# A change to a kernel

A Trainium2 kernel in Tile. Each change is traced through the code before it is run; then its result is given, and at the end why.

## The inputs

From the reference program:

~~~python
D_MODEL = 1024
BATCH = 1
SEQ = 128
DEPTH = 2
DEC_BATCH = 1
DEC_SEQ = 1024
PAST_LEN = 128
GRID_W = 64
RWKV_HEAD = 64
N_RWKV = 4
D_RWKV = N_RWKV * RWKV_HEAD
LORA_W = 64
LORA_A = 64
GN_EPS = 64e-5
MLA_HEADS = 8
MLA_NOPE = 64
MLA_ROPE = 32
MLA_V = 64
D_MLA = MLA_HEADS * MLA_V
Q_RANK = 256
KV_RANK = 128
ROPE_BASE = 10000.0
ROPE_PAIRS_AXIS = MLA_ROPE // 4
SOFTMAX_SCALE = (MLA_NOPE + MLA_ROPE) ** -0.5
Q_BLOCK = 128
LRU_BLOCKS = 4
LRU_BLOCK = 64
D_LRU = LRU_BLOCKS * LRU_BLOCK
CONV_W = 4
CONV_LEFT = 2
LRU_C = 8.0
IN_SIZES = (D_RWKV, D_RWKV, D_RWKV, D_RWKV, Q_RANK, KV_RANK, MLA_ROPE, D_MLA, D_LRU, D_LRU)
D_IN = sum(IN_SIZES)
D_MIX = D_RWKV + D_MLA + D_LRU
ALPHA = (2 * DEPTH) ** 0.25
OUT_INIT = (8 * DEPTH) ** -0.25
LN_EPS = 1e-5
kernel_name = "hybrid_rwkv7_mla_rglru_diffusion_step"
~~~

The reference program's inputs, by name, type and shape:

~~~text
x_prompt: float32 [1, 128, 1024]
x_sample: float32 [1, 1024, 1024]
state_rwkv: float32 [1, 2, 2, 4, 64, 64]
cache_mla_ckv: float32 [1, 2, 128, 128]
cache_mla_krope: float32 [1, 2, 128, 32]
state_lru: float32 [1, 2, 2, 256]
c: float32 [1, 1024]
c_ctx: float32 [1024]
w_mod: float32 [2, 1024, 3072]
b_mod: float32 [2, 3072]
w_in: float32 [2, 1024, 2464]
rw_w0: float32 [2, 2, 256]
rw_w1: float32 [2, 2, 1024, 64]
rw_w2: float32 [2, 2, 64, 256]
rw_a0: float32 [2, 2, 256]
rw_a1: float32 [2, 2, 1024, 64]
rw_a2: float32 [2, 2, 64, 256]
rw_kk: float32 [2, 256]
rw_ka: float32 [2, 256]
rw_rk: float32 [2, 4, 64]
rw_lnx_g: float32 [2, 256]
rw_lnx_b: float32 [2, 256]
mla_qnorm: float32 [2, 256]
mla_wuq: float32 [2, 256, 768]
mla_kvnorm: float32 [2, 128]
mla_wukv: float32 [2, 128, 1024]
lru_conv_w: float32 [2, 4, 256]
lru_conv_b: float32 [2, 256]
lru_wa: float32 [2, 2, 4, 64, 64]
lru_ba: float32 [2, 2, 256]
lru_wx: float32 [2, 2, 4, 64, 64]
lru_bx: float32 [2, 2, 256]
lru_lambda: float32 [2, 2, 256]
w_out: float32 [2, 1024, 1024]
ln_g: float32 [2, 1024]
ln_b: float32 [2, 1024]
~~~

## The kernel

This version passes the check below. Parts that the changes do not touch are left out, as marked.

~~~python
import math
from contextlib import ExitStack
import numpy as np
import concourse.bass as bass
import concourse.tile as tile
from concourse import bass_utils, mybir
from concourse._compat import with_exitstack
F32 = mybir.dt.float32
F32R = mybir.dt.float32r
AF = mybir.ActivationFunctionType
ALU = mybir.AluOpType
AX = mybir.AxisListType
ADD, SUB, MUL, POW, MAX = ALU.add, ALU.subtract, ALU.mult, ALU.pow, ALU.max
L = 2
# ... lines 15 to 17 left out
NT = NS + NP
NTILE = NT // 128
KT = D // 128
BLK = 384
NBLK = NT // BLK
NCH = NT // 64
H = 8
ALPHA = (2 * L) ** 0.25
LN_EPS = 1e-5
RMS_EPS = 1e-6
GN_EPS = 64e-5
SM_SCALE = 96 ** -0.5
LWS = -0.5 * math.exp(-0.5)
# ... lines 31 to 36 stand in the diff
V_CW, V_CB, V_BA, V_BX, V_LAM, V_H0, NV = 41, 49, 51, 55, 59, 63, 67
C_ID, C_MASK, C_RST, C_SEL, C_HALF, C_KCOS, C_KSIN, C_OM, C_BM, NC_ = 0, 128, 384, 640, 642, 644, 788, 932, 940, 944
FT_LW, FT_LA, FT_K, FT_R, FT_G, FT_XL, FT_GL, FT_GM, NFT = 0, 1, 2, 4, 6, 8, 10, 12, 16
@with_exitstack
def hybrid_kernel(ctx: ExitStack, tc: tile.TileContext, x_in, cT_in, kc_in, rope_in, vec_in,
                  bgate_in, lnx_in, lngb_in, kvrow_in, wmod_in, wft_in, wtk_in, w2_in, wuq_in,
                  wukv_in, lruw_in, wout_in, st_in, ckvc_in, krc_in,
                  x_out, st_out, ckv_out, kr_out, lru_out, dbg=None, layers=L):
    nc = tc.nc
    dbg = dbg or {}
    PS = bass.MemoryType.PSUM
    cp = ctx.enter_context(tc.tile_pool(name="cp", bufs=1))
    sb = ctx.enter_context(tc.tile_pool(name="sb", bufs=1))
    dr = ctx.enter_context(tc.tile_pool(name="dr", bufs=1, space=bass.MemoryType.DRAM))
    pp = ctx.enter_context(tc.tile_pool(name="pp", bufs=1, space=PS))
    BUFS = {"t": 10, "rw2": 8, "q": 6, "pe": 4, "ls": 2, "ep": 2, "kp": 5, "mxb": 1, "sm": 6, "smr": 2, "abz": 2}
    WORDS = {"t": 3072, "rw2": 516, "ep": 256}
    uid = [0]
    def T(tag, shape, dt=F32, bufs=None):
        uid[0] += 1
        return sb.tile(shape, dt, name=f"{tag}_{uid[0]}", tag=tag, bufs=bufs or BUFS[tag])
    def shaped(v, shape):
        names = "abcdefg"[:len(shape) - 1]
        if len(names) == 1:
            return v
        return v.rearrange(f"p ({' '.join(names)}) -> p {' '.join(names)}", **dict(zip(names[:-1], shape[1:-1])))
    def W(tag, shape, dt=F32):
        n = int(np.prod(shape[1:]))
        return shaped(T(tag, [128, WORDS.get(tag, 512)], dt)[: shape[0], :n], shape)
    def cut(t, at, shape):
        return shaped(t[: shape[0], at:at + int(np.prod(shape[1:]))], shape)
    PB = {"a": 2, "b": 2, "pv": 1, "cx": 1, "rw": 2}
    def P(tag="a"):
        uid[0] += 1
        return pp.tile([128, 512], F32, name=f"ps_{tag}_{uid[0]}", tag=tag, bufs=PB[tag])
    dma = nc.sync.dma_start
    mm = nc.tensor.matmul
    act = nc.scalar.activation
    vtt, vts, vstt = nc.vector.tensor_tensor, nc.vector.tensor_scalar, nc.vector.scalar_tensor_tensor
    gtt = nc.gpsimd.tensor_tensor
# ... lines 77 to 81 left out
    ident = kc[:, C_ID:C_ID + 128]
    mask = kc[:, C_MASK:C_MASK + 256].rearrange("p (d c) -> p d c", d=2)
    rst = kc[:, C_RST:C_RST + 256]
# ... lines 85 to 106 left out
    def dram(shape, name, bufs=1):
        uid[0] += 1
        return dr.tile(shape, F32, name=f"{name}_{uid[0]}", tag=name, bufs=bufs)
# ... lines 110 to 130 left out
    def adaln(l, ada, n0, n1, tag, half_=None, pt=None):
# ... lines 132 to 169 left out
    def norm_x(l, i):
        st = T("sm", [128, 16])
# ... lines 172 to 178 left out
    def norm_u(l, modT, i, tag="rw2"):
        s = 0 if i < NS // 128 else 1
        for hf, xt in enumerate(xs_[l, i]):
            ps = P("rw")
            for j in range(4):
                nc.tensor.transpose(ps[:, 128 * j:128 * j + 128], xt[:, 128 * j:128 * j + 128], ident)
            uf = W(tag, [128, 4, 128])
            for j in range(4):
                k = 4 * hf + j
                act(uf[:, j, :], ps[:, 128 * j:128 * j + 128], AF.Identity, bias=modT[:, k, s:s + 1], scale=modT[:, 8 + k, s:s + 1])
# ... lines 189 to 195 left out
    for l in range(layers):
        last = l == L - 1
        vec, modT, gate_row = ada
        def vc(base, i=0, n=1):
            return vec[:, base + i:base + i + n]
        hv = sb.tile([128, 24], F32, name=f"hv{l}", tag="hv", bufs=2)
        nc.vector.tensor_scalar(hv[:, 0:8], vec[:, V_W0:V_W0 + 8], 0.5, None, op0=MUL)
        nc.vector.tensor_scalar(hv[:, 8:16], vec[:, V_BA:V_BA + 8], 0.5, None, op0=MUL)
        nc.vector.tensor_scalar(hv[:, 16:18], vec[:, V_KA:V_KA + 2], 0.5, None, op0=MUL)
        kah = hv[:, 16:18]
        omk = hv[:, 18:20]
        nc.vector.tensor_scalar(omk, kah, -1.0, 1.0, op0=MUL, op1=ADD)
        sp = sb.tile([128, 24], F32, name=f"sp{l}", tag="sp", bufs=2)
# ... lines 209 to 211 left out
        vtt(y_, lam, p_, op=ALU.min)
        act(y_, y_, AF.Exp)
        nc.vector.tensor_scalar(z_, y_, 2.0, None, op0=ADD)
        nc.vector.reciprocal(z_, z_)
        vtt(z_, z_, y_, op=MUL)
        vtt(z2, z_, z_, op=MUL)
        nc.vector.memset(m4sp, 1.0 / 17.0)
        for n_ in (15, 13, 11, 9, 7, 5, 3, 1):
            vtt(m4sp, m4sp, z2, op=MUL)
            nc.vector.tensor_scalar(m4sp, m4sp, 1.0 / n_, None, op0=ADD)
        vtt(m4sp, m4sp, z_, op=MUL)
        nc.vector.tensor_scalar(p_, p_, 0.0, -4.0, op0=MAX, op1=MUL)
        vstt(m4sp, m4sp, -8.0, p_, MUL, ADD)
        Ub = {}
        def make_u(i):
            b, bt = divmod(i, 3)
            if b not in Ub:
                Ub[b] = W("t", [128, KT, BLK], F32R), W("t", [128, KT, BLK], F32R)
            cs = slice(128 * bt, 128 * bt + 128)
            for hf, uf in enumerate(ufs[l, i] if (l, i) in ufs else norm_u(l, modT, i)):
# ... lines 232 to 245 stand in the diff
        ckvl = sb.tile([128, 1280], F32R, name=f"ckvl{l}", tag="ckvl", bufs=1)
        kvrow = sb.tile([128, 128], F32, name=f"kvrow{l}", tag="kvrow", bufs=1)
        dma(kvrow, kvrow_in[l:l + 1].to_broadcast([128, 128]))
        raw = W("ls", [128, 128])
        dma(raw, ckvc_in[l])
        nc.scalar.copy(ckvh[:, 0:128], raw)
        vtt(ckvl[:, 0:128], raw, ckvh[:, 0:128], op=SUB)
        def u_tile(i):
            h_, l_ = Ub[i // 3]
            cs = slice(128 * (i % 3), 128 * (i % 3) + 128)
            return [(h_[:, k, cs], l_[:, k, cs], wh[:, k, :], wl[:, k, :]) for k in range(KT)]
        krT_d = dram([32, NKS + 128], "krT_d")
        make_u(ORDER[0])
        for n_, i in enumerate(ORDER):
            for j in ORDER[n_ + 2:n_ + 3]:
                load_x(l, j)
            for j in ORDER[n_ + 1:n_ + 2]:
                make_u(j)
            for j in ORDER[n_ + 2:n_ + 3]:
                norm_x(l, j)
            if n_ == CQ_AT:
                w1 = W("t", [128, KT, 384], F32R), W("t", [128, KT, 384], F32R)
                load_split(*w1, wtk_in[l, :, :, 288:672])
            ps = P("a")
            ts_ = slice(128 * i, 128 * i + 128)
            mm3(ps[:, :288], u_tile(i))
            vt = W("pe", [128, 288])
            nc.scalar.copy(vt, ps[:, :288])
            dma(v_d[ts_].rearrange("t e f c -> t (e f c)"), vt[:, 0:256])
            kr = vt[:, 256:288]
            if i == NTILE - 1:
                dma(kr_out[l], kr)
            kx = kr.rearrange("p (j e) -> p j e", e=2)
            tr = W("ls", [128, 6, 16])
            ko = W("ep", [128, 16, 2])
            vtt(tr[:, 0], kx[:, :, 0], kcos[:, i], op=MUL)
            vtt(tr[:, 1], kx[:, :, 1], ksin[:, i], op=MUL)
            vtt(tr[:, 2], kx[:, :, 0], ksin[:, i], op=MUL)
            vtt(tr[:, 3], kx[:, :, 1], kcos[:, i], op=MUL)
            vtt(ko[:, :, 0], tr[:, 0], tr[:, 1], op=SUB)
            vtt(ko[:, :, 1], tr[:, 2], tr[:, 3], op=ADD)
            pt = P("b")
            nc.tensor.transpose(pt[:32, :128], ko.rearrange("p a b -> p (a b)"), ident)
            kT = W("ls", [32, 128])
            nc.scalar.copy(kT, pt[:32, :128])
            dma(krT_d[:, 128 + 128 * i:256 + 128 * i], kT)
        wh, wl = w1
        wq_t = [T("t", [128, 3072], F32R) for _ in range(2)]
# ... lines 294 to 303 left out
        def queries(b, g):
# ... lines 305 to 314 left out
            else:
# ... lines 316 to 319 left out
                t1, t2 = W("pe", [128, BLK]), W("pe", [128, BLK])
# ... lines 321 to 357 left out
        def lru_conv(f, c0, n, tag):
# ... lines 359 to 368 left out
            for j in range(1, 4):
                vstt(xc, xp[:, j:j + n], vc(V_CW, 2 * j + f), xc, MUL, ADD)
            return xc
        def lru_piece(f, p):
            n = NP if p == 2 else 512
            if p == 0:
                lw_ = W("q", [128, 4, 128])
                dma(lw_, lruw_in[l, f])
                lru[f] = dict(w=lw_, xc=[lru_conv(f, 512 * j, 512, "q") for j in range(2)])
            st = lru[f]
            lw_ = st["w"]
            xcs = [lru_conv(f, NS, NP, "rw2")] * 2 if p == 2 else [st["xc"][p], st["xc"][1 - p]]
            ab = []
            for e in range(2):
                ci = 2 * e + f
                xc = xcs[e]
                pr, pi = P("cx"), P("rw")
                mm(pr[:, :n], lhsT=lw_[:, e, :], rhs=xc, start=True, stop=True)
                mm(pi[:, :n], lhsT=lw_[:, 2 + e, :], rhs=xc, start=True, stop=True)
                tr, a_, q_ = W("rw2", [128, n]), W("rw2", [128, n]), W("rw2", [128, n])
                b_ = W("q" if p == 0 else "rw2", [128, n])
                act(tr, pr[:, :n], AF.Tanh, bias=hv[:, 8 + ci:9 + ci], scale=0.5)
                act(a_, tr, AF.Exp, bias=m4sp[:, ci:ci + 1], scale=m4sp[:, ci:ci + 1])
                act(tr, tr, AF.Tanh, bias=m4sp[:, ci:ci + 1], scale=m4sp[:, ci:ci + 1])
                gtt(q_, a_, a_, op=MUL)
                vstt(q_, q_, 1.0, tr, ADD, MUL)
                act(tr, pi[:, :n], AF.Tanh, bias=hv[:, 12 + ci:13 + ci], scale=0.5)
                vstt(b_, tr, 1.0, xc, ADD, MUL)
                ab.append((a_, b_, q_))
            for a_, b_, q_ in ab:
                act(q_, q_, AF.Sqrt, scale=-0.25)
            for e, (a_, b_, q_) in enumerate(ab):
                ci = 2 * e + f
                vtt(b_, b_, q_, op=MUL)
                h0 = 0.0 if p == 2 else vc(V_H0, ci) if p == 0 else st["h"][e][:, 511:512] if e == 0 else st["h"][e][:, 0:1]
                av, bv = (a_, b_) if e == 0 else (a_[:, ::-1], b_[:, ::-1])
                nc.vector.tensor_tensor_scan(bv, av, bv, h0, op0=MUL, op1=ADD)
            h = [b_ for _, b_, _ in ab]
            if p == 0:
                st["h"] = h
                return
            if p == 2:
                nc.vector.tensor_copy(lru_fin[:, f:f + 1], h[0][:, n - 1:n])
                nc.vector.tensor_copy(lru_fin[:, 2 + f:3 + f], h[1][:, 0:1])
            for c0, hf, hb in ((NS, h[0], h[1]),) if p == 2 else ((0, st["h"][0], h[1]), (512, h[0], st["h"][1])):
                gl = W("rw2", [128, n])
                dma(gl, gate_d[2 + f, :, c0:c0 + n])
                vtt(hf, hf, hb, op=ADD)
# ... lines 417 to 429 stand in the diff
            if n_ % 3 == 0:
                nt_ = min(3, NFT - n_)
                wh, wl = W("t", [128, KT, 384], F32R), W("t", [128, KT, 384], F32R)
                for q_ in range(nt_):
                    load_split(wh[:, :, 128 * q_:128 * q_ + 128], wl[:, :, 128 * q_:128 * q_ + 128], wft_in[l, order[n_ + q_]])
            o = 128 * (n_ % 3)
# ... lines 436 to 452 stand in the diff
                        i = 3 * j + q_
                        mm(ssk[:, 4 * i + 2 * f:4 * i + 2 * f + 2], lhsT=sq[:, 128 * q_:128 * q_ + 128], rhs=half, start=True, stop=True)
# ... lines 455 to 463 stand in the diff
                        mm(bps[:, 4 * i + 2 * f:4 * i + 2 * f + 2], lhsT=rk[:, 128 * q_:128 * q_ + 128], rhs=half, start=True, stop=True)
                elif FT_XL <= t < FT_XL + 2:
                    nc.scalar.copy(e, ps)
                    dma(xl_d[t - FT_XL, :, bs], e)
                else:
                    gi = t - FT_G if t < FT_XL else (t - FT_GL + 2)
                    act(e, ps, AF.Tanh, scale=0.5)
                    vstt(e, e, 1.0, ps, ADD, MUL)
                    dma(gate_d[gi, :, bs], e)
            if t == FT_R + 1:
                bt_ = T("smr", [128, 2, NTILE, 2])
                nc.vector.tensor_scalar(bt_.rearrange("p e i f -> p (i f) e"), bps[:, :36].rearrange("p (a e) -> p a e", e=2), 0.5, None, op0=MUL)
                for eo in range(2):
                    for q_ in range(2):
                        dma(bon[64 * eo:64 * eo + 64, q_::2, :], bt_[64 * q_:64 * q_ + 64, eo])
                inv = T("smr", [128, 36])
                nc.vector.tensor_scalar(inv, ssk[:, :36], 1e-24, None, op0=MAX)
                gtt(inv, inv, nhalf.to_broadcast([128, 36]), op=POW)
                pt = P("rw")
# ... lines 483 to 506 stand in the diff
        wk = [W("kp", [128, 512], F32R) for _ in range(2)]
        wv = [W("q", [128, 512], F32R) for _ in range(2)]
        for j, (wh_, wl_) in enumerate((wk, wv)):
            raw = W("ls", [128, 512])
            dma(raw, wukv_in[l, :, 512 * j:512 * j + 512])
            nc.scalar.copy(wh_, raw)
            vtt(wl_, raw, wh_, op=SUB)
        wk_h, wk_l = wk
        Vp = W("kp", [128, 512])
        V0, V1 = W("t", [128, 6, 512]), T("t", [128, 3072])
        ktT = [T("t", [128, 3072]) for _ in range(2)]
        kt = [shaped(t_[:, 0:2 * NKS].bitcast(F32R), [128, 2, NKS]) for t_ in ktT]
        def val(i):
            return V0[:, i, :] if i < 6 else V1[:, 512 * (i - 6):512 * (i - 5)] if i < 9 else Vp
        for i in range(10):
            ps = P("a")
            ks = slice(128 * i, 128 * i + 128)
            mm3(ps, [(ckvh[:, ks], ckvl[:, ks], wv[0], wv[1])])
            (nc.vector.tensor_copy if i % 2 else nc.scalar.copy)(val(i), ps)
        ktp = [t_[:, 2 * NKS:2 * NKS + 512].bitcast(F32R) for t_ in ktT]
        one = W("ls", [128, 512])
        nc.vector.memset(one[96:100], 1.0)
        ktz = [(k_[:, e], NKS) for k_ in kt for e in range(2)] + [(k_, 512) for k_ in ktp]
        for n_, (k_, n) in enumerate(ktz):
            nc.gpsimd.memset(k_[96:128, 0:n].bitcast(F32), 0.0)
            if n_ % 2 == 0:
                for o in range(0, n, 384):
                    m = min(384, n - o)
                    nc.gpsimd.tensor_copy(k_[96:100, o:o + m], one[96:100, :m])
        for o, n, src in ((0, 128, krc_in[l]), (128, 512, krT_d[:, 128:640]), (640, 512, krT_d[:, 640:1152]), (NKS, 128, krT_d[:, NKS:NKS + 128])):
            raw = W("pe", [128, 512])
            dma(raw[64:96, :n], src)
            for b in range(2):
                if o < NKS:
                    dh, dl, rr = kt[b][64:96, 0, o:o + n], kt[b][64:96, 1, o:o + n], raw[64:96, :n]
                else:
                    dh, dl = (k_[64:96, 256 * b:256 * b + 256].rearrange("p (h t) -> p h t", h=2) for k_ in ktp)
# ... lines 544 to 551 stand in the diff
        nc.vector.tensor_scalar(lnx, lnx, 0.5, None, op0=MUL)
        N_d = dram([2, 4, 2, 65, 64], "N_d")
        sets = [T("t", [128, 3072]) for _ in range(3)]
        s3, s4, s5 = (T("t", [128, 3072]) for _ in range(3))
        wsets = []
        for i in range(3):
# ... lines 558 to 568 stand in the diff
        U_ = cut(s5, 1792, [128, 16, 16])
        X = cut(s5, 2048, [128, 16, 16])
        XO = cut(s5, 2304, [128, 16, 16])
        Bdc = cut(s5, 2560, [128, 2, 8, 16])
        tmp = s5[:, 2816:2880]
        fl3 = lambda t: t.rearrange("p a b c -> p (a b c)")
# ... lines 575 to 646 stand in the diff
            for eo in range(2):
# ... lines 648 to 659 stand in the diff
                R_ = slice(64 * eo, 64 * eo + 64)
                dst = N_d[0, 0, eo, 0:64, :]
                dma(bass.AP(tensor=dst.tensor, offset=dst.offset, ap=[[64, 64], [2 * 4160, 8], [1, 64]]),
                    abz[R_].rearrange("p d s f t -> p (d s f) t"))
            for d in range(2):
                for eo in range(2):
                    R_ = slice(64 * eo, 64 * eo + 64)
                    gtt(Of[R_, d].rearrange("p a (b c) -> p a b c", b=4), abz[R_, d].rearrange("p s f (b c) -> p (s f) b c", b=4),
                        omask[R_, d, None, :, None].to_broadcast([64, 4, 4, 16]), op=MUL)
            for d in range(2):
                src = N_d[d, 0, 0, 0:1, 0:1]
                dma(U_[96 * d:96 * d + 32], bass.AP(tensor=src.tensor, offset=src.offset, ap=[[1040, 32], [64, 16], [1, 16]]))
# ... lines 672 to 674 left out
            for t in range(15, 0, -1):
                n = 16 - t
                tv = tmp[0:64, 0:t * n].rearrange("p (a b) -> p a b", a=t)
                vtt(tv, U_[0:64, 0:t, t:t + 1].to_broadcast([64, t, n]), X[0:64, t:t + 1, t:16].to_broadcast([64, t, n]), op=MUL)
                vtt(X[0:64, 0:t, t:16], X[0:64, 0:t, t:16], tv, op=ADD)
            nc.scalar.copy(XO[0:32], X[0:32])
            nc.vector.tensor_copy(flat(XO)[32:64], flat(X)[32:64, ::-1])
            nc.scalar.copy(XO[64:96], X[0:32].rearrange("p a b -> p b a"))
            nc.vector.tensor_copy(XO[96:128], X[32:64, ::-1, ::-1].rearrange("p a b -> p b a"))
            X_d = dram([2, 2, 4, 2, 64, 16], "X_d", 2)
            dma(X_d.rearrange("o d a e i j -> (o d a e i j)").rearrange("(p x) -> p x", p=128), flat(XO))
            for eo in range(2):
                dma(Bdc[64 * eo:64 * eo + 64], X_d[:, :, :, eo].rearrange("o d a i j -> i o (d a) j"))
            for o, t_, ttt in ((1, BdT, vtt), (0, Bd, gtt)):
                ttt(t_.rearrange("p d a (b j) -> p (d a) b j", b=4), Bdc[:, o, :, None, :].to_broadcast([128, 8, 4, 16]),
                    bmask[:, None, :, None].to_broadcast([128, 8, 4, 16]), op=MUL)
            def product(lhsT, rhs):
                ps = P("rw")
                pv_ = ps.rearrange("p (d a t) -> p d a t", d=2, a=4)
                for d in range(2):
                    for a in range(4):
                        for eo in range(2):
                            R_ = slice(64 * eo, 64 * eo + 64)
                            mm(pv_[R_, d, a], lhsT=lhsT[R_, d, a], rhs=rhs[R_, d, a], start=True, stop=True)
                return pv_
            nc.scalar.copy(HT, product(Of, BdT))
            Y1, Y2 = Of, BdT
            vtt(fl3(Y1), fl3(product(HT, Bd)), fl3(Bd), op=ADD)
            vtt(fl3(Y2), fl3(product(HT, Y1)), fl3(Bd), op=ADD)
            vtt(tt.rearrange("p d s f t -> p (d s f t)"), fl3(product(HT, Y2)), fl3(Bd), op=ADD)
        half_ = lambda eo: slice(64 * eo, 64 * eo + 64)
        def load_v(w, s, sv):
            f_, b_ = w["fc"][s], w["bc"][s]
            lo, hi = min(f_, b_), max(f_, b_)
            for eo in range(2):
                src = v_d[64 * lo:64 * lo + 1, eo]
                dma(sv[half_(1 - eo), eo].rearrange("p d f v -> p d (f v)"),
                    bass.AP(tensor=src.tensor, offset=src.offset, ap=[[256, 64], [64 * 256 * (hi - lo), 2], [1, 128]]))
            return w, s, sv if f_ < b_ else sv[:, :, ::-1]
        def set_state(st, ST):
            sv = st[2]
            nc.scalar.copy(sv[0:64, 0], ST[0:64])
            nc.scalar.copy(sv[64:128, 1], ST[64:128])
# ... lines 718 to 724 stand in the diff
            at = (s, 1 - s)
            v4 = lambda t: t.rearrange("p (d f v) -> p d f v", d=2, f=2)
            pR, pY = v4(pX[:, 0:256]), v4(pX[:, 256:512])
            if s:
                pR, pY = pY, pR
# ... lines 730 to 741 stand in the diff
                for eo in range(2):
                    h_ = half_(eo)
                    mm(pS[h_, d, f, :], lhsT=tt[h_, d, at[d], f, :], rhs=rs[h_, d, f, :], start=True, stop=True)
            nc.vector.tensor_copy(sv[0:64, 0], pS[0:64])
            nc.scalar.copy(sv[64:128, 1], pS[64:128])
            for d, f in units:
                for eo in range(2):
# ... lines 749 to 755 stand in the diff
                for eo in range(2):
                    h_ = half_(eo)
                    mm(pR[h_, d, f, :], lhsT=abr[h_, d, at[d], f, :], rhs=sv[h_, eo, d, f, :], start=True, stop=True)
            vtt(ys, pR, ys, op=ADD)
            dst = yr_d[0, w["fc"][s], 0:1, 0:1]
            dma(bass.AP(tensor=dst.tensor, offset=dst.offset, ap=[[128, 128], [128 * 128 * (NCH + w["bc"][s] - w["fc"][s]), 2], [1, 128]]),
                ys.rearrange("p d f v -> p d (f v)"))
            return SN
        def group_norm(c0, n):
            g = 2 * n
            y, y1 = W("rw2", [128, n, 128]), W("rw2", [128, n, 128])
            dma(y, yr_d[0, c0:c0 + n].rearrange("c p f -> p c f"))
            dma(y1, yr_d[1, c0:c0 + n].rearrange("c p f -> p c f"))
            vtt(y, y, y1, op=ADD)
            st = T("gst", [128, 8, 6], bufs=1)
            mv = T("gmv", [128, 8, 2], bufs=1)
            rs = T("smr", [128, 16])
            yv = y.rearrange("p c (f v) -> p (c f) v", f=2)
            for i_ in range(g):
                nc.vector.bn_stats(st[:, i_], yv[:, i_])
            for i_ in range(g):
                nc.vector.bn_aggr(mv[:, i_], st[:, i_:i_ + 1])
            rsqrt(rs[:, 0:g], mv[:, 0:g, 1], g, GN_EPS, "smr")
            for i_ in range(g):
                vts(yv[:, i_], yv[:, i_], mv[:, i_, 0:1], rs[:, i_:i_ + 1], op0=SUB, op1=MUL)
            y4 = y.rearrange("p c (f v) -> p c f v", f=2)
            vtt(y4, y4, lnx[:, 0, None].to_broadcast([128, n, 2, 64]), op=MUL)
            gtt(y4, y4, lnx[:, 1, None].to_broadcast([128, n, 2, 64]), op=ADD)
            vt = W("rw2", [128, n, 128])
# ... lines 785 to 787 left out
            gtt(vt8, vt8, bon[:, c0:c0 + n].rearrange("p c f -> p (c f)")[:, :, None].to_broadcast([128, g, 64]), op=MUL)
            vtt(yv, yv, vt8, op=ADD)
            for f in range(2):
                pt = P("rw")
                ptv = pt.rearrange("p (c e t) -> p c e t", c=4, e=2)
                for c in range(n):
                    nc.tensor.transpose(pt[0:64, 128 * c:128 * c + 128], y4[:, c, f], ident)
                gt = W("rw2", [128, n, 64])
                dma(gt.rearrange("p c t -> p (c t)"), gate_d[f, :, 64 * c0:64 * (c0 + n)])
                for eo in range(2):
                    R_ = slice(64 * eo, 64 * eo + 64)
                    vtt(gt[R_], ptv[0:64, 0:n, eo], gt[R_], op=MUL)
# ... lines 800 to 802 left out
        STp = new_state()
        nc.vector.memset(STp, 0.0)
        STs = new_state()
        dma(STs, st_in[l])
# ... lines 807 to 809 left out
        steps = {0: load_v(wsets[0], 0, svs[0])}
        set_state(steps[0], STp)
        invert(wsets[0])
        prep(1)
        for i in range(9):
            for s in range(2):
                q = 2 * i + s
                nxt = None
# ... lines 818 to 829 stand in the diff
                invert(wsets[(i + 1) % 3])
            if i == 6:
                group_norm(16, 2)
                group_norm(4, 4)
                group_norm(8, 4)
            if i == 7:
                group_norm(2, 2)
                group_norm(12, 2)
        if dbg.get("stop") == "rwkv":
            continue
        def keys(h):
            b = h % 2
            hs = slice(64 * h, 64 * h + 64)
            for o in range(0, NKS, 384):
                ps = P("a")
                mm3(ps[0:64, :384], [(wk_h[:, hs], wk_l[:, hs], ckvh[:, o:o + 384], ckvl[:, o:o + 384])])
                dh, dl = (kt[b][0:64, e, o:o + 384] for e in range(2))
                nc.scalar.copy(dh, ps[0:64, :384])
                vtt(dl, ps[0:64, :384], dh, op=SUB)
        def prompt_keys(g):
            ps = P("a")
            for j in range(4):
                hs = slice(64 * (4 * g + j), 64 * (4 * g + j) + 64)
                mm3(ps[0:64, 128 * j:128 * j + 128], [(wk_h[:, hs], wk_l[:, hs], ckvh[:, NKS:], ckvl[:, NKS:])])
            nc.scalar.copy(ktp[0][0:64], ps[0:64])
            vtt(ktp[1][0:64], ps[0:64], ktp[0][0:64], op=SUB)
        qs_ = [(W("q", [128, 512], F32R), W("q", [128, 512], F32R)) for _ in range(3)]
        for pair in qs_:
            for t_ in pair:
                nc.gpsimd.memset(t_[96:128].bitcast(F32), 0.0)
        def prep_unit(u):
            h, q0 = u["h"], u["q0"]
            qh, qo = qs_[u["i"] % 3]
            ql = qo[0:96].bitcast(F32)
            for d_, r0, n in ((qn_d, 0, 64), (qr_d, 64, 32)):
                if q0 < NS:
                    dma(ql[r0:r0 + n], d_[n * h:n * h + n, q0:q0 + 512])
                else:
                    dma(ql[r0:r0 + n].rearrange("p (h t) -> p h t", h=4), d_[n * h:n * (h + 4), q0:].rearrange("(h p) t -> p h t", h=4))
            nc.scalar.copy(qh[0:96], ql)
            gtt(qo[0:96], ql, qh[0:96], op=SUB)
            mx = T("sm", [128, 16])
            m1 = T("sm", [128, 16])
            if q0 < NS:
                for qt in range(4):
                    qc = qh[0:96, 128 * qt:128 * qt + 128]
                    p0, p1 = P("b"), P("b")
# ... lines 877 to 883 left out
                for qt in range(4):
                    cs = slice(128 * qt, 128 * qt + 128)
# ... lines 886 to 888 left out
            else:
                ps = P("b")
                for qt in range(4):
                    cs = slice(128 * qt, 128 * qt + 128)
# ... lines 893 to 899 left out
        def attend(u):
            h, q0, qh, qo = (u[n] for n in ("h", "q0", "qh", "qo"))
# ... lines 902 to 908 left out
            ls = None
            for j in range(nkt):
# ... lines 911 to 921 left out
                if ls is None:
                    ls = pe
                else:
                    sum_ = W("ls", [128, 512]) if j == 1 else ls
                    gtt(sum_, ls, pe, op=ADD)
                    ls = sum_
            o_ = W("ep", [128, 256])
            nc.scalar.copy(o_, pv[:, 0:256])
            pl = P("b")
# ... lines 931 to 956 left out
        for at, h in PROMPT_AT:
# ... lines 958 to 969 left out
        for i, u in enumerate(us):
            if i + 2 < len(us):
                prepare(i + 2)
            k_ = len(ada_todo) // (len(us) - i) + (len(ada_todo) % (len(us) - i) > 0)
# ... lines 974 to 1004 left out
        for n_, i in enumerate(ORDER):
# ... lines 1006 to 1024 left out
            st = T("sm", [128, 16])
# ... lines 1026 to 1075 left out
def _layout(x_prompt, x_sample, state_rwkv, cache_mla_ckv, cache_mla_krope, state_lru, c, c_ctx,
# ... lines 1077 to 1079 left out
    A = np.asarray
    C = np.ascontiguousarray
# ... lines 1082 to 1100 left out
    w2 = C(np.stack([A(rw_w2).reshape(L, 128, 256), A(rw_a2).reshape(L, 128, 256)], 2))
# ... lines 1102 to 1113 left out
    st = A(state_rwkv)[0].reshape(L, 2, 2, 2, 64, 64)
    st = C(st.transpose(0, 3, 5, 1, 2, 4).reshape(L, 128, 2, 2, 64))
# ... lines 1116 to 1126 left out
_OUTS = [(NT, D), (L, 128, 2, 2, 64), (L, 128, 128), (L, 128, 32), (L, 128, 4)]
def kernel(**inputs):
# ... lines 1129 to 1139 left out
    x, st, ckv, kr, lru = (np.asarray(r.results[0][f"out_{i}_dram"]) for i in range(len(_OUTS)))
    st = st.reshape(L, 2, 64, 2, 2, 64).transpose(0, 3, 4, 1, 5, 2).reshape(1, L, 2, 4, 64, 64)
    lru = lru.reshape(L, 128, 2, 2).transpose(0, 2, 3, 1).reshape(1, L, 2, 256)
    return (x[NS:][None], x[:NS][None], np.ascontiguousarray(st), ckv[None], kr[None], np.ascontiguousarray(lru))
~~~

## The check

Each version is built for the chip and then run in the instruction-level simulator with its race detector on. The run must end, and the outputs must be finite and agree with the reference within bounds. A version can fail by a data race, a semaphore race, a deadlock, NaN or inf, wrong values, a read of memory that it has not written, or a refusal by the build. The simulator fills memory that was never written with NaN and refuses most reads of bytes that still belong to an earlier tile. Tile gives a tile its slot at its first write; tiles of one tag take their slots in the order in which the code first writes them, while other ready work may be reordered; a deadlock over slots is found when the kernel is built.

## Change 1, to the kernel above

~~~diff
--- before.py
+++ after.py
@@ -31,6 +31,8 @@
 NKS = 128 + NS
 CQ_AT = 4
 ORDER = (2,3,8,4,5,6,1,0,7)
+LRU_AT = 8
+RW_AT = {8: (8,), 9: (0,), 10: (7,), 11: (1,), 12: (6,), 13: (2,), 14: (5,), 15: (3, 4)}
 PROMPT_AT = ((0, 0), (9, 4))
 XW = 1154
 V_BM, V_W0, V_A0, V_KK, V_KA, V_RK, V_QN, V_KVN = 0, 24, 28, 32, 34, 36, 38, 40
@@ -232,14 +234,19 @@
                 hi = Ub[b][0][:, 4 * hf:4 * hf + 4, cs]
                 nc.vector.tensor_copy(hi, uf)
                 gtt(Ub[b][1][:, 4 * hf:4 * hf + 4, cs], uf, hi, op=SUB)
-        rkk_d = dram([NCH, 128, 3, 2, 64], "rkk_d")
-        hid_d = dram([NCH, 128, 2, 64], "hid_d")
+        rk_d = dram([NTILE, 128, 2, 2, 128], "rk_d")
+        hid_d = dram([NTILE, 128, 2, 128], "hid_d")
+        zr_d = dram([2, NTILE, 128, 2, 2, 2, 64], "zr_d")
+        bk_d = dram([2, NTILE, 128, 2, 2, 2, 64], "bk_d")
         v_d = dram([NT, 2, 2, 64], "v_d")
         gate_d = dram([8, 128, NT], "gate_d")
         xl_d = dram([2, 128, NT], "xl_d")
         qn_d, qr_d = dram([H * 64, NT], "qn_d"), dram([H * 32, NT], "qr_d")
         yT_d = dram([NTILE, 128, KT, 128], "yT_d")
         yr_d = dram([2, NCH, 128, 128], "yr_d")
+        wcs = sb.tile([128, 2, NCH, 2], F32, name=f"wcs{l}", tag="wcs", bufs=1)
+        w2 = sb.tile([128, 2, 256], F32, name=f"w2_{l}", tag="w2", bufs=1)
+        dma(w2, w2_in[l])
         bon = sb.tile([128, NCH, 2], F32, name=f"bon{l}", tag="bon", bufs=1)
         wh, wl = w1
         ckvh = sb.tile([128, 1280], F32R, name=f"ckvh{l}", tag="ckvh", bufs=1)
@@ -417,13 +424,67 @@
                 vstt(hf, hf, 0.5, gl, MUL, MUL)
                 i0 = c0 // 128
                 dma(yT_d[i0:i0 + n // 128, :, 6 + f, :].rearrange("i p t -> p i t"), hf.rearrange("p (i t) -> p i t", t=128))
+        inv_d = dram([NTILE, 2, 2, 128], "inv_d")
+        def rwkv_tile(i):
+            D4 = [128, 2, 2, 128]
+            fl = lambda t: t.rearrange("p d f t -> p (d f t)")
+            both = lambda t: t[:, None].to_broadcast(D4)
+            rk, ibn = W("rw2", D4), W("rw2", D4)
+            dma(rk, rk_d[i])
+            r_, k_, ib, nkk = rk[:, 0], rk[:, 1], ibn[:, 0], ibn[:, 1]
+            for eo in range(2):
+                src = inv_d[i, 0, eo, 0:1]
+                dma(ib[64 * eo:64 * eo + 64], bass.AP(tensor=src.tensor, offset=src.offset, ap=[[0, 64], [256, 2], [1, 128]]))
+            hid = T("hid", [128, 2, 128], bufs=1)
+            dma(hid, hid_d[i])
+            for f in range(2):
+                vstt(nkk[:, f], k_[:, f], vc(V_KK, f), ib[:, f], MUL, MUL)
+            tw, ta = W("rw2", D4), W("rw2", D4)
+            for a, (t_, tag) in enumerate(((tw, "cx"), (ta, "rw"))):
+                ps = shaped(P(tag), D4)
+                for d in range(2):
+                    rows = slice(64 * d, 64 * d + 64)
+                    for f in range(2):
+                        mm(ps[:, d, f], lhsT=w2[rows, a, 128 * f:128 * f + 128], rhs=hid[rows, a], start=True, stop=True)
+                for d in range(2):
+                    for f in range(2):
+                        b_ = 4 * a + 2 * d + f
+                        act(t_[:, d, f], ps[:, d, f], AF.Tanh, bias=hv[:, b_:b_ + 1], scale=0.5)
+            lw_, Lc = tw, W("rw2", D4)
+            nc.vector.tensor_scalar(fl(lw_), fl(tw), LWS, LWS, op0=MUL, op1=ADD)
+            f1 = lambda t, d: t[:, d].rearrange("p f t -> p (f t)")
+            nc.vector.tensor_tensor_scan(f1(Lc, 0), rst, f1(lw_, 0), 0.0, op0=MUL, op1=ADD)
+            nc.vector.tensor_tensor_scan(f1(Lc, 1)[:, ::-1], rst, f1(lw_, 1)[:, ::-1], 0.0, op0=MUL, op1=ADD)
+            eLx, eL, eLm = W("rw2", D4), lw_, Lc
+            gtt(fl(eLx), fl(Lc), fl(lw_), op=SUB)
+            act(fl(eLx), fl(eLx), AF.Exp)
+            act(fl(eL), fl(Lc), AF.Exp)
+            act(fl(eLm), fl(Lc), AF.Exp, scale=-1.0)
+            q0, q1 = (0, 0) if i == NTILE - 1 else (2 + 2 * i, 16 - 2 * i)
+            nc.vector.tensor_copy(wcs[:, 0, q0:q0 + 2].rearrange("p q f -> p f q"), eL[:, 0, :, 63::64])
+            nc.vector.tensor_copy(wcs[:, 1, q1:q1 + 2].rearrange("p q f -> p f q"), eL[:, 1, :, 64::-64])
+            kx = W("rw2", D4)
+            for f in range(2):
+                vts(kx[:, :, f], ta[:, :, f], kah[:, f:f + 1], omk[:, f:f + 1], op0=MUL, op1=ADD)
+            vtt(kx, kx, both(k_), op=MUL)
+            vstt(ta, ta, 1.0, both(nkk), ADD, MUL)
+            ch = lambda t: t.rearrange("p f (c t) -> p (f c) t", c=2)
+            for d in range(2):
+                zr, bk = W("abz", [128, 2, 2, 2, 64]), W("ls", [128, 2, 2, 2, 64])
+                at = lambda t, x: t[:, :, :, x].rearrange("p f c t -> p (f c) t")
+                gtt(at(zr, 0), ch(nkk), ch(eLx[:, d]), op=MUL)
+                gtt(at(zr, 1), ch(r_), ch(eL[:, d]), op=MUL)
+                vstt(at(bk, 0), ch(ta[:, d]), -0.5, ch(eLm[:, d]), MUL, MUL)
+                vtt(at(bk, 1), ch(kx[:, d]), ch(eLm[:, d]), op=MUL)
+                for t_, t_d in ((zr, zr_d), (bk, bk_d)):
+                    dma(t_d[d, i], t_)
         ada_todo = [(l, ada, n, h_) for n in range(8, 12) for h_ in range(2)] if l == 0 else []
         if l + 1 < layers:
             ada = adaln_begin(l + 1)
             ada_todo += [(l + 1, ada, n, h_) for n in range(12) for h_ in range(2)]
         ssk = P("b")
         bps = P("pv")
-        c6 = lambda t: t.rearrange("p (c t) -> p c t", c=6)
+        c3 = lambda t: t.rearrange("p (i t) -> p i t", i=3)
         order = [FT_XL, FT_XL + 1, FT_K, FT_K + 1, FT_R, FT_R + 1, FT_GL, FT_GL + 1, FT_LW, FT_LA, FT_G, FT_G + 1,
                  FT_GM, FT_GM + 1, FT_GM + 2, FT_GM + 3]
         for n_, t in enumerate(order):
@@ -436,17 +497,17 @@
             for j in range(NBLK):
                 ps = P("a")
                 bs = slice(BLK * j, BLK * j + BLK)
-                cs = slice(6 * j, 6 * j + 6)
+                is_ = slice(3 * j, 3 * j + 3)
                 mm3(ps[:, :BLK], [(wh[:, k, o:o + 128], wl[:, k, o:o + 128], Ub[j][0][:, k, :], Ub[j][1][:, k, :]) for k in range(KT)])
                 ps = ps[:, :BLK]
                 e = W("pe", [128, BLK])
                 if t in (FT_LW, FT_LA):
                     act(e, ps, AF.Tanh if t == FT_LW else AF.Copy)
-                    dma(hid_d[cs, :, t - FT_LW, :].rearrange("c p t -> p c t"), c6(e))
+                    dma(hid_d[is_, :, t - FT_LW, :].rearrange("i p t -> p i t"), c3(e))
                 elif FT_K <= t < FT_K + 2:
                     f = t - FT_K
                     nc.scalar.copy(e, ps)
-                    dma(rkk_d[cs, :, 1, f, :].rearrange("c p t -> p c t"), c6(e))
+                    dma(rk_d[is_, :, 1, f, :].rearrange("i p t -> p i t"), c3(e))
                     sq = W("ls", [128, BLK])
                     act(sq, ps, AF.Square, scale=vc(V_KK, f))
                     for q_ in range(3):
@@ -455,9 +516,9 @@
                 elif FT_R <= t < FT_R + 2:
                     f = t - FT_R
                     nc.scalar.copy(e, ps)
-                    dma(rkk_d[cs, :, 0, f, :].rearrange("c p t -> p c t"), c6(e))
+                    dma(rk_d[is_, :, 0, f, :].rearrange("i p t -> p i t"), c3(e))
                     rk = W("ls", [128, BLK])
-                    dma(c6(rk), rkk_d[cs, :, 1, f, :].rearrange("c p t -> p c t"))
+                    dma(c3(rk), rk_d[is_, :, 1, f, :].rearrange("i p t -> p i t"))
                     vstt(rk, ps, vc(V_RK, f), rk, MUL, MUL)
                     for q_ in range(3):
                         i = 3 * j + q_
@@ -483,24 +544,14 @@
                 nc.tensor.transpose(pt[:36, :128], inv, ident)
                 iv = W("ls", [36, 128])
                 nc.scalar.mul(iv, pt[:36, :128], -1.0)
-                inv_d = dram([NTILE, 2, 2, 128], "inv_d")
                 dma(inv_d.rearrange("i f e t -> (i f e) t"), iv)
-                for f in range(2):
-                    for jj in range(NBLK):
-                        ib = W("rw2", [128, 3, 128])
-                        for eo in range(2):
-                            src = inv_d[3 * jj:3 * jj + 3, f, eo, :]
-                            dma(ib[64 * eo:64 * eo + 64], bass.AP(tensor=src.tensor, offset=src.offset,
-                                                                  ap=[[0, 64], [512, 3], [1, 128]]))
-                        e = W("rw2", [128, BLK])
-                        dma(c6(e), rkk_d[6 * jj:6 * jj + 6, :, 1, f, :].rearrange("c p t -> p c t"))
-                        vstt(e, e, vc(V_KK, f), ib.rearrange("p a b -> p (a b)"), MUL, MUL)
-                        dma(rkk_d[6 * jj:6 * jj + 6, :, 2, f, :].rearrange("c p t -> p c t"), c6(e))
             for l_, a_, n, h_ in ada_todo[:1] if n_ >= 0 else []:
                 adaln(l_, a_, n, n + 1, "kp", h_, "rw")
             ada_todo = ada_todo[1:] if n_ >= 0 else ada_todo
-            if 8 <= n_ < 14:
-                lru_piece(*divmod(n_ - 8, 3))
+            if LRU_AT <= n_ < LRU_AT + 6:
+                lru_piece(*divmod(n_ - LRU_AT, 3))
+            for i in RW_AT.get(n_, ()):
+                rwkv_tile(i)
         dma(lru_out[l], lru_fin)
         if dbg.get("stop") == "win":
             continue
@@ -544,8 +595,6 @@
                     rr = raw[64:96, None, :n].to_broadcast([32, 2, n])
                 nc.scalar.copy(dh, rr)
                 vtt(dl, rr, dh, op=SUB)
-        w2 = sb.tile([128, 2, 256], F32, name=f"w2_{l}", tag="w2", bufs=1)
-        dma(w2, w2_in[l])
         lnx = sb.tile([128, 2, 2, 64], F32, name=f"lnx{l}", tag="lnx", bufs=1)
         for eo in range(2):
             dma(lnx[64 * eo:64 * eo + 64], lnx_in[l, eo:eo + 1].rearrange("o a b c -> o (a b c)").to_broadcast([64, 256]))
@@ -558,11 +607,9 @@
             wsets.append(dict(
                 ezr=cut(sets[i], 0, [128, 2, 2, 2, 2, 2, 64]),
                 bkt=cut(sets[i], 2048, [128, 2, 2, 2, 2, 64]),
+                bk=cut(s4, 1024 * i, [128, 2, 2, 2, 2, 64]),
                 abr=cut(s3, 1024 * i, [128, 2, 2, 2, 64]),
                 tt=cut(s3, 1024 * i + 512, [128, 2, 2, 2, 64])))
-        rkk = cut(s4, 0, [128, 2, 2, 3, 2, 64])
-        bk = cut(s4, 1536, [128, 2, 2, 2, 3, 64])
-        hid = cut(s5, 0, [128, 2, 2, 64])
         svs = [cut(s5, 256 + 512 * i, [128, 2, 2, 2, 64]) for i in range(2)]
         U8 = [128, 2, 4, 64]
         Of, Bd, BdT, HT = cut(s5, 1280, U8), cut(V1, 1536, U8), cut(V1, 2048, U8), cut(V1, 2560, U8)
@@ -575,72 +622,33 @@
         flat = lambda t: t.rearrange("p a b -> p (a b)")
         def prep_window(w, fc, bc):
             w.update(fc=fc, bc=bc)
-            ezr, bkt, abr = w["ezr"], w["bkt"], w["abr"]
+            ezr, bk, bkt, abr = w["ezr"], w["bk"], w["bkt"], w["abr"]
             abz = w["abz"] = W("abz", [128, 2, 2, 2, 64])
-            for d, c in ((0, fc[0]), (1, bc[1])):
-                dma(rkk[:, d].rearrange("p s a b c -> p s (a b c)"), rkk_d[c:c + 2].rearrange("s p a b c -> p s (a b c)"))
-                dma(hid[64 * d:64 * d + 64].rearrange("p s a t -> p s (a t)"), hid_d[c:c + 2, 64 * d:64 * d + 64].rearrange("s p a t -> p s (a t)"))
-            S8 = [128, 2, 2, 2, 64]
-            tw, ta = W("rw2", S8), W("rw2", S8)
-            for d in range(2):
-                pl = P("rw")
-                plv = pl.rearrange("p (a s f t) -> p a s f t", a=2, s=2, f=2)
-                rows = slice(64 * d, 64 * d + 64)
-                for a in range(2):
-                    for f in range(2):
-                        mm(plv[:, a, :, f, :], lhsT=w2[rows, a, 128 * f:128 * f + 128], rhs=hid[rows, :, a, :], start=True, stop=True)
-                for f in range(2):
-                    act(tw[:, d, :, f, :], plv[:, 0, :, f, :], AF.Tanh, bias=hv[:, 2 * d + f:2 * d + f + 1], scale=0.5)
-                    act(ta[:, d, :, f, :], plv[:, 1, :, f, :], AF.Tanh, bias=hv[:, 4 + 2 * d + f:5 + 2 * d + f], scale=0.5)
-            fl = lambda t: t.rearrange("p d s f t -> p (d s f t)")
-            f2 = lambda t: t.rearrange("p d s f t -> p d (s f t)")
-            f4 = lambda t: t.rearrange("p d s f t -> p (d s) f t")
-            f8 = lambda t: t.rearrange("p d s f t -> p (d s f) t")
-            lw_, Lc = tw, W("rw2", S8)
-            nc.vector.tensor_scalar(fl(lw_), fl(tw), LWS, LWS, op0=MUL, op1=ADD)
-            nc.vector.tensor_tensor_scan(f2(Lc)[:, 0], rst, f2(lw_)[:, 0], 0.0, op0=MUL, op1=ADD)
-            nc.vector.tensor_tensor_scan(f2(Lc)[:, 1, ::-1], rst, f2(lw_)[:, 1, ::-1], 0.0, op0=MUL, op1=ADD)
-            eLx, eL, eLm = W("rw2", S8), lw_, Lc
-            gtt(fl(eLx), fl(Lc), fl(lw_), op=SUB)
-            act(fl(eLx), fl(eLx), AF.Exp)
-            act(fl(eL), fl(Lc), AF.Exp)
-            act(fl(eLm), fl(Lc), AF.Exp, scale=-1.0)
-            wc = w["wc"] = T("wc", [128, 2, 2, 2], bufs=4)
-            nc.vector.tensor_copy(wc[:, 0], eL[:, 0, :, :, 63])
-            nc.vector.tensor_copy(wc[:, 1], eL[:, 1, ::-1, :, 0])
-            r4, k4, nkk4 = (rkk[:, :, :, i].rearrange("p d s f t -> p (d s) f t") for i in range(3))
-            kx = W("rw2", S8)
-            for f in range(2):
-                act(f4(kx)[:, :, f, :], f4(ta)[:, :, f, :], AF.Identity, scale=kah[:, f:f + 1], bias=omk[:, f:f + 1])
-            vtt(f4(kx), f4(kx), k4, op=MUL)
-            t1 = ta
-            vstt(t1.rearrange("p d s f t -> p (d s) (f t)"), t1.rearrange("p d s f t -> p (d s) (f t)"), 1.0,
-                 nkk4.rearrange("p a f t -> p a (f t)"), ADD, MUL)
-            bk8 = bk.rearrange("p d s f o t -> p (d s f) o t")
-            vstt(bk8[:, :, 1, :], f8(t1), -0.5, f8(eLm), MUL, MUL)
+            def load(dst, src_d, p0, n):
+                f_, b_ = fc[0] // 2, bc[0] // 2
+                src = src_d[0, f_, p0:p0 + 1, 0, 0, 0, 0:1]
+                dma(dst.rearrange("p d f s z t -> p d (f s z t)"),
+                    bass.AP(tensor=src.tensor, offset=src.offset, ap=[[512, n], [128 * 512 * (NTILE + b_ - f_), 2], [1, 512]]))
+            load(bk, bk_d, 0, 128)
             for eo in range(2):
-                R_ = slice(64 * eo, 64 * eo + 64)
-                ez = ezr[R_, eo].rearrange("p d s f z t -> p (d s) f z t")
-                vtt(ez[:, :, :, 0, :], nkk4[R_], f4(eLx)[R_], op=MUL)
-                gtt(ez[:, :, :, 1, :], r4[R_], f4(eL)[R_], op=MUL)
-                vtt(bk8[R_, :, 2 - 2 * eo, :], f8(kx)[R_], f8(eLm)[R_], op=MUL)
-            bkf = bk.rearrange("p d s f o t -> p d s f (o t)")
+                load(ezr[64 * eo:64 * eo + 64, eo], zr_d, 64 * eo, 64)
+            bkf = bk.rearrange("p d f s z t -> p d f s (z t)")
+            B_, Q_ = slice(0, 64), slice(64, 128)
             for s in range(2):
                 for eo in range(2):
                     pa = P("rw")
                     R_ = slice(64 * eo, 64 * eo + 64)
                     K_ = slice(64 * (1 - eo), 64 * (1 - eo) + 64)
-                    o = 64 * (1 - eo)
                     pav = pa.rearrange("p (d f c) -> p d f c", d=2, f=2)
                     for d in range(2):
                         for f in range(2):
-                            mm(pav[:, d, f, :], lhsT=bkf[R_, d, s, f, o:o + 128], rhs=ezr[R_, eo, d, s, f].rearrange("p z t -> p (z t)"),
+                            mm(pav[:, d, f, :], lhsT=bkf[R_, d, f, s], rhs=ezr[R_, eo, d, f, s].rearrange("p z t -> p (z t)"),
                                start=True, stop=True)
                     for d in range(2):
-                        vtt(ezr[K_, eo, d, s].rearrange("p f z t -> p f (z t)"), pav[K_, d],
-                            mask[K_, d, None, :].to_broadcast([64, 2, 128]), op=MUL)
-                    nc.scalar.copy(abz[R_, :, s], pav[R_, :, :, 0:64])
-                    nc.scalar.copy(abr[R_, :, s], pav[R_, :, :, 64:128])
+                        vtt(ezr[K_, eo, d, :, s].rearrange("p f z t -> p f (z t)"), pav[Q_, d],
+                            mask[Q_, d, None, :].to_broadcast([64, 2, 128]), op=MUL)
+                    nc.scalar.copy(abz[R_, :, s], pav[B_, :, :, 0:64])
+                    nc.scalar.copy(abr[R_, :, s], pav[B_, :, :, 64:128])
             for d in range(2):
                 v_ = abr[:, d].rearrange("p s f t -> p (s f) t")
                 gtt(v_, v_, mask[:, d, None, 64:128].to_broadcast([128, 4, 64]), op=MUL)
@@ -648,12 +656,15 @@
                 pb = P("rw")
                 pbv = pb.rearrange("p (d s f k) -> p d s f k", d=2, s=2, f=2)
                 R_ = slice(64 * eo, 64 * eo + 64)
-                o = 64 * (1 - eo)
                 for d in range(2):
                     for s in range(2):
                         for f in range(2):
-                            nc.tensor.transpose(pbv[:, d, s, f, :], bkf[R_, d, s, f, o:o + 128], ident[R_, R_])
-                nc.scalar.copy(bkt[:, eo], pbv)
+                            nc.tensor.transpose(pbv[:, d, s, f, :], bkf[R_, d, f, s], ident[R_, R_])
+                if eo == 0:
+                    nc.scalar.copy(bkt[:, eo], pbv)
+                else:
+                    nc.scalar.copy(bkt[B_, eo], pbv[Q_])
+                    nc.vector.tensor_copy(bkt[Q_, eo], pbv[B_])
         def invert(w):
             abz, tt = w["abz"], w["tt"]
             for eo in range(2):
@@ -718,7 +729,7 @@
         def new_state():
             return T("st", [128, 2, 2, 64], bufs=3)
         pX = P("cx")
-        def chain(st, ST, nxt):
+        def chain(q, st, ST, nxt):
             w, s, sv = st
             ezr, bkt, abr, tt = w["ezr"], w["bkt"], w["abr"], w["tt"]
             units = [(d, f) for d in range(2) for f in range(2)]
@@ -730,12 +741,12 @@
             pS, pN = pR, pY
             for d, f in units:
                 for eo in range(2):
-                    mm(pR[half_(eo), d, f, :], lhsT=ezr[:, eo, d, at[d], f, 0, :], rhs=sv[:, eo, d, f, :], start=True, stop=True)
+                    mm(pR[half_(eo), d, f, :], lhsT=ezr[:, eo, d, f, at[d], 0, :], rhs=sv[:, eo, d, f, :], start=True, stop=True)
             rs = T("rs", [128, 2, 2, 64], bufs=1)
             nc.vector.tensor_copy(rs, pR)
             for d, f in units:
                 for eo in range(2):
-                    mm(pY[half_(eo), d, f, :], lhsT=ezr[:, eo, d, at[d], f, 1, :], rhs=sv[:, eo, d, f, :], start=True, stop=True)
+                    mm(pY[half_(eo), d, f, :], lhsT=ezr[:, eo, d, f, at[d], 1, :], rhs=sv[:, eo, d, f, :], start=True, stop=True)
             ys = T("ys", [128, 2, 2, 64], bufs=2)
             nc.scalar.copy(ys, pY)
             for d, f in units:
@@ -749,7 +760,7 @@
                     mm(pN[half_(eo), d, f, :], lhsT=bkt[:, eo, d, at[d], f, :], rhs=sv[:, eo, d, f, :], start=True, stop=True)
             SN = new_state()
             vtt(SN, pN, ST, op=ADD)
-            vtt(SN, SN, w["wc"][:, :, s, :, None].to_broadcast([128, 2, 2, 64]), op=MUL)
+            vtt(SN, SN, wcs[:, :, q, :, None].to_broadcast([128, 2, 2, 64]), op=MUL)
             if nxt is not None:
                 set_state(nxt, SN)
             for d, f in units:
@@ -818,12 +829,12 @@
                 if q < 17:
                     nxt = steps[q + 1] = load_v(wsets[(q + 1) // 2 % 3], (q + 1) % 2, svs[(q + 1) % 2])
                 if i == 0:
-                    STp = chain(steps[q], STp, nxt if s == 0 else None)
+                    STp = chain(q, steps[q], STp, nxt if s == 0 else None)
                     if s == 1:
                         dma(st_out[l], STp)
                         set_state(nxt, STs)
                 else:
-                    STs = chain(steps[q], STs, nxt)
+                    STs = chain(q, steps[q], STs, nxt)
             if i + 2 < 9:
                 prep(i + 2)
             if i + 1 < 9:
~~~

### Trace

1. Hunks in order.
 - Constants `LRU_AT = 8` and the `RW_AT` schedule, keys 8 to 15, tiles 8,0,7,1,6,2,5,3,4.
 - DRAM: `rkk_d` becomes `rk_d` (per tile, no nkk slot). `hid_d` becomes `[9,128,2,128]`. New `zr_d`, `bk_d`. SBUF `wcs` is new, and `w2` moves earlier.
 - New `rwkv_tile(i)`: tags rw2, hid, cx, rw, abz, ls. `inv_d` is allocated earlier.
 - Projection loop: `c6` becomes `c3`, with writes per tile.
 - The nkk block after FT_R+1 is removed. `lru_piece` keeps its place, and `rwkv_tile` calls are added after it.
 - `w2` is removed from its later place. Window views: `bk` per set in s4; `rkk` and `hid` go.
 - `prep_window` loads bk and ezr from DRAM. Mask and copy partitions change from K_/R_ to Q_/B_. bkt halves are swapped for eo=1.
 - `chain` takes q, reads `ezr[..., f, at[d], ...]`, and scales by `wcs[:, :, q]`.

2. Constants: NT=1152, NTILE=9, NBLK=3, NCH=18. For j=0, `is_` is 0:3; for j=2 it is 6:9. `c3(e)` views 384 as 3x128, which matches `rk_d[is_, :, 1, f, :]` as [3,128,128] rearranged to p i t. The three blocks cover tiles 0 to 8.

3. Who writes what `rwkv_tile` reads? `rk_d[i]` has slot 1 written at n_=2,3 and slot 0 at n_=4,5. `inv_d` is written at n_=5, inside `if t == FT_R + 1`. The first tile call is at n_=8, so both are complete in code order. The inv access uses offset i*512 + eo*128 with [256,2] over f and [1,128] over t, which agrees with [NTILE, f, e, t].

4. Are both halves of `hid_d` written before the first call? The order list by index is 0,1 XL; 2,3 K; 4,5 R; 6,7 GL; 8 FT_LW; 9 FT_LA; 10,11 G; 12 to 15 GM. The store is `dma(hid_d[is_, :, t - FT_LW, :]...)`. FT_LW=0 fills slot 0 at n_=8, and FT_LA=1 fills slot 1 at n_=9. After the block loop of n_=8 comes `for i in RW_AT.get(n_, ())` with RW_AT[8]=(8,), so `rwkv_tile(8)` is traced there. It executes `dma(hid, hid_d[i])`, reading all of `hid_d[8]`, slot 1 included. The only writer of slot 1 is the FT_LA pass, one trip later. In layer 0 nothing else has written that tile under that name. Tile draws dependencies in traced order, so the later write becomes a write-after-read and waits for this load; no reordering can supply the data. The 128x128 floats of `hid_d[8, :, 1]` are never written at the read. Is the value used? With a=1, `mm(..., rhs=hid[rows, a])` takes it, `act(t_[:, d, f], ...)` puts it in `ta`, and `ta` feeds kx, bk and then `bk_d[d, 8]`. It is live. The other calls, n_=9 onward, follow the FT_LA stores.

5. PSUM in `rwkv_tile`: `ps = shaped(P(tag), D4)` is one bank. For d=0, rows 0:64 of lhsT and rhs write `ps[:, 0, f]`; for d=1, rows 64:128 write `ps[:, 1, f]`, both on all 128 partitions. Two row tiles therefore write one bank and the same quadrants, back to back. The Trainium skill's PSUM page says different row tiles may not access one bank at the same time and that such pairs raise PSUM_COLLISION. The old code took `pl = P("rw")` inside the d loop, so each row tile had its own bank. No line separates the d=0 and d=1 matmuls here. This is a second fault, a bank conflict, in every tile call. It comes after the hid load, since these matmuls read `hid`.

6. Slots of rw2 (8): rk, ibn, tw, ta, Lc, eLx, kx are seven live; `lw_`, `eL`, `eLm` are aliases. LRU p=0 keeps its h in "q". The call fits. The ls tag has two slots and takes one bk per d, each freed by its store. abz has two as well. No cycle appears.

7. Scan: `rst` is 256 wide and `f1(lw_, 0)` is 2x128=256. The old reset had period 64 over s,f,t; the new run f,(c t) also has chunks of 64. `wcs` for d=0 takes columns 63 and 127. For d=1, `64::-64` gives 64 then 0: chunk 1 first, then chunk 0, as the backward pass needs. Slots: i=8 gives q 0:2 for both; i=0 gives 2:4 and 16:18; i=7 gives 16:18 and 2:4. Every q is covered.

8. `load`: the source step between d is 128*512*(9+b_-f_). One d plane of `bk_d` is 9*128*512, so d=1 lands on tile b_. Partition step 512 matches 2*2*2*64. For eo=1, p0=64 and n=64 fill partitions 64 to 127 of ezr, while the other half comes from the mask product.

9. Product halves: lhsT `bkf[R_, d, f, s]` has columns z=0 (b) then z=1 (k), so output rows 0:64 are B_ and 64:128 are Q_. The masked Q_ part goes to K_. VectorE and ScalarE take one start for the source and another for the destination; only one tensor input is PSUM. The mask operand at Q_ starts with the PSUM slice. The mask's rows for that half lie in left-out lines, but the old code used it on both halves. For eo=1 the transpose is also B then K, and bkt is swapped by two copies. That agrees with the sv layout.

10. Space: wcs adds 288 bytes and hid 1024, wc leaves. The growth is small and the total cannot be formed. s4 holds 3x1024=3072 floats, exactly its size.

11. Weighing: the load of `hid_d[8]` slot 1 precedes its only writer on every schedule, in layer 0, and comes before the matmuls of step 5. Its content would be the simulator's NaN fill, so NaN is the consequence; the row-tile bank conflict is the second fault. The forecast is failure by reading memory never written.

Verdict before the run: it reads memory that it has not written, or goes out of bounds (chance of passing: 3 in 100).

### Result

The version produced NaN or inf.

~~~text
NonfiniteError: hid_d_55_310 has 16384 nan elements, 50%
~~~

## Trying a fix

Step 4 found this fault: the 16384 NaN elements are slot 1 of `hid_d[8]`, 128 x 128, half of the tile's 32768. `RW_AT[8]` must move to trip 9, after FT_LA. The shared bank of step 5 is mended too, with one PSUM tile per row tile.

~~~diff
--- before.py
+++ after.py
@@ -33,5 +33,5 @@
 ORDER = (2,3,8,4,5,6,1,0,7)
 LRU_AT = 8
-RW_AT = {8: (8,), 9: (0,), 10: (7,), 11: (1,), 12: (6,), 13: (2,), 14: (5,), 15: (3, 4)}
+RW_AT = {9: (8, 0), 10: (7,), 11: (1,), 12: (6,), 13: (2,), 14: (5,), 15: (3, 4)}
 PROMPT_AT = ((0, 0), (9, 4))
 XW = 1154
@@ -442,10 +442,9 @@
             tw, ta = W("rw2", D4), W("rw2", D4)
             for a, (t_, tag) in enumerate(((tw, "cx"), (ta, "rw"))):
-                ps = shaped(P(tag), D4)
                 for d in range(2):
+                    ps = shaped(P(tag), D4)
                     rows = slice(64 * d, 64 * d + 64)
                     for f in range(2):
                         mm(ps[:, d, f], lhsT=w2[rows, a, 128 * f:128 * f + 128], rhs=hid[rows, a], start=True, stop=True)
-                for d in range(2):
                     for f in range(2):
                         b_ = 4 * a + 2 * d + f
~~~

All nine tile calls now follow both stores into `hid_d`, and each tile is still called once. Trip 9 makes two calls, as trip 15 already does. Each PSUM tile is read by its own `act` calls before its slot is reused, so `cx` with one slot should not deadlock. No space is added. The main risk is a value or race fault later in the new window path, which the NaN stop hid. Chance of passing: 82 in 100.

The patched version passed the check.

The run confirms the moved first call in one pass; it was not run on a chip. It does not prove the bank hunk alone, since no run tested it apart and none reported that conflict. The patch cures the read of unwritten memory and gives up tile 8's call in trip 8. Placing `FT_LW` and `FT_LA` earlier in `order` would be another place to mend.

## Why change 1 failed

The deciding rule comes from the code and from the stated NaN fill: Tile draws dependencies in traced order, so a store traced after a load can only wait for it, never feed it. The old kernel read `hid_d` only in `prep_window`, after the whole projection loop, which kept these lines safe.

A chip would be harmed: slot 1 would hold leftover DRAM bytes, which reach `ta` and from there `bk_d` for tile 8 (not run).

The trace in hindsight. The forecast was right. Step 4 decided it: slot 1 of the tile that `rwkv_tile(8)` loads has its only writer one trip later. Step 11 named NaN as the consequence. The result settles that read only.

Step 5's second fault, two row tiles (`rows` 0:64 and 64:128) writing one bank in the same quadrants, was not reported. The patched version does not have it: with `ps = shaped(P(tag), D4)` inside the `d` loop, each row tile takes its own PSUM tile. Step 9 rested on left-out mask rows. Its claim that source and destination starts may differ names no source, but the unchanged kernel, which passes the check, does this on ScalarE in `nc.scalar.copy(XO[64:96], X[0:32].rearrange("p a b -> p b a"))` and on VectorE in `vtt(gt[R_], ptv[0:64, 0:n, eo], gt[R_], op=MUL)`. Step 10 formed no space total.

To carry over. When a consumer is moved into the loop that produces its data, list for every slot of the loaded tile the trip that writes it, and check the first scheduled call against the latest of them. When matmuls from different row tiles are regrouped, check also that they do not write the same quadrants of one PSUM bank with no wait between them.
